# A change to a kernel

A Trainium2 kernel in raw Bass. Each change is traced through the code before it is run; then its result is given, and at the end why.

## The inputs

From the reference program:

~~~python
D_MODEL = 1024
BATCH = 1
SEQ = 1024
DEPTH = 1
D_LRU = 1024
LRU_HEADS = 16
LRU_BW = D_LRU // LRU_HEADS
RG_C = 8.0
CONV_K = 4
D_SSD = 1024
SSD_HEAD_DIM = 64
SSD_HEADS = D_SSD // SSD_HEAD_DIM
SSD_GROUPS = 4
SSD_STATE = 128
SSD_CHUNK = 128
SSD_CONV_DIM = D_SSD + 2 * SSD_GROUPS * SSD_STATE
D_MIX = D_LRU + D_SSD
IN_COLS = 2 * D_LRU + D_SSD + SSD_CONV_DIM + SSD_HEADS
MOE_GROUPS = 4
EXPERTS_PER_GROUP = 8
N_EXPERTS = MOE_GROUPS * EXPERTS_PER_GROUP
TOP_K = 2
D_EXPERT = 512
MOE_BLOCK = 128
EPS = 1e-6
kernel_name = "hybrid_rglru_ssd_hmoe_trunk"
~~~

The reference program's inputs, by name, type and shape:

~~~text
x: float32 [1, 1024, 1024]
norm_mix: float32 [1, 1024]
w_in: float32 [1, 1024, 5136]
lru_conv_w: float32 [1, 4, 1024]
lru_conv_b: float32 [1, 1024]
lru_wa: float32 [1, 16, 64, 64]
lru_ba: float32 [1, 16, 64]
lru_wx: float32 [1, 16, 64, 64]
lru_bx: float32 [1, 16, 64]
lru_lambda: float32 [1, 1024]
lru_norm: float32 [1, 1024]
ssd_conv_w: float32 [1, 4, 2048]
ssd_conv_b: float32 [1, 2048]
ssd_dt_bias: float32 [1, 16]
ssd_a_log: float32 [1, 16]
ssd_d: float32 [1, 16]
ssd_norm: float32 [1, 1024]
w_out: float32 [1, 2048, 1024]
norm_ffn: float32 [1, 1024]
w_coarse: float32 [1, 1024, 4]
b_coarse: float32 [1, 4]
w_fine: float32 [1, 4, 1024, 8]
b_fine: float32 [1, 4, 8]
w_gate: float32 [1, 32, 1024, 512]
w_up: float32 [1, 32, 1024, 512]
w_down: float32 [1, 32, 512, 1024]
final_norm: float32 [1024]
~~~

## The kernel

This version passes the check below. Parts that the changes do not touch are left out, as marked.

~~~python
from contextlib import ExitStack
import numpy as np
import concourse.bass as bass
from concourse import mybir
F32 = mybir.dt.float32
F32R = mybir.dt.float32r
I32 = mybir.dt.int32
ALU = mybir.AluOpType
ACT = mybir.ActivationFunctionType
AX_X = mybir.AxisListType.X
P = 128
D = 1024
SEQ = 1024
KT = D // P
TT = SEQ // P
# ... lines 16 to 20 left out
NE = MG * EG
# ... lines 22 to 39 left out
CH = KT + DE // P
KD = DE // P
HL = 6
# ... lines 43 to 51 left out
class Steps:
    def __init__(self, eng, sem):
        self.eng, self.sem, self.done, self.turn = eng, sem, 0, None
    def link(self, ins):
        ins.then_inc(self.sem, 1)
        self.done += 1
        self.eng.wait_ge(self.sem, self.done if self.turn is None else self.turn + self.done)
    def begin(self, i, per):
        self.turn, self.first, self.per = i * per, self.done, per
    def end(self, trips):
        assert self.done - self.first == self.per, (self.done - self.first, self.per)
        self.turn, self.done = None, self.first + trips * self.per
def link(eng, ins, sem, value):
    ins.then_inc(sem, 1)
    eng.wait_ge(sem, value)
# ... lines 67 to 69 left out
def overflow_blocks(eng, n_over, body):
    def some(lo, hi):
        with eng.Fori(lo, hi) as o:
# ... lines 73 to 77 left out
def build(nc, a):
    with ExitStack() as ctx:
# ... lines 80 to 88 left out
        ps = ctx.enter_context(nc.psum_tensor("ps", [P, 8, 512], F32))
# ... lines 90 to 93 left out
        ones = sb("ones", [P, P])
# ... lines 95 to 168 left out
        XB, YB, SGH = sb("XB", [P, D]), sb("YB", [P, D]), sb("SGH", [P, 2 * DE])
# ... lines 170 to 174 left out
        XBS = [XB[:, :], late[:, 7, :]]
        ring_gu = sb("ring_gu", [P, KT, D])
        split_c = sb("split_c", [P, 6, D], F32R)
        stay = sb("stay", [P, 4864])
        ring = [ring_gu[:, j, :] if j < KT else ring_dn[:, j - KT, :] for j in range(CH)]
        parts = [t[:, n, :] for t, m in ((split_a, 2), (split_b, 4), (split_c, 6))
                 for n in range(m)]
        WH, WL = parts[0::2], parts[1::2]
# ... lines 183 to 185 left out
        def sems(*names):
            return [sem(n) for n in names]
        const_in, more_in, late_in = sems("const_in", "more_in", "late_in")
        x_in = [sem(f"x_in{t}") for t in range(TT)]
        act_step, dve_step, pool_step = sems("act_step", "dve_step", "pool_step")
        par_done, ones_ready, dg_ready, nm_mm = sems(
            "par_done", "ones_ready", "dg_ready", "nm_mm")
        dev_ready, xn_ready, xt_ready, xh_ready, xl_ready = sems(
            "dev_ready", "xn_ready", "xt_ready", "xh_ready", "xl_ready")
        vr_ready, vt_mm, acs_mm, row_mm, sp_arg, sp_exp, dt_ready, scr_out = sems(
            "vr_ready", "vt_mm", "acs_mm", "row_mm", "sp_arg", "sp_exp", "dt_ready", "scr_out")
        g_in = [sem(f"g_in{k}") for k in range(RAW)]
        g_lo, g_used = sems("g_lo", "g_used")
        tap_x, cv_x, silu_x = sems("tap_x", "cv_x", "silu_x")
        z_act, z_out, tap_u, u_ready, wblk_in, gt_mm, gate_act = sems(
            "z_act", "z_out", "tap_u", "u_ready", "wblk_in", "gt_mm", "gate_act")
        a2_act, m2_ready, sq_act, lru_done, g_act, lru_g, hr_out, sq_l, accl = sems(
            "a2_act", "m2_ready", "sq_act", "lru_done", "g_act", "lru_g", "hr_out", "sq_l",
            "accl")
        l_in = sems("l_in0", "l_in1")
        ea_in = sem("ea_in")
        xp_mm, ts_mm, st_mm, yo_mm, y_mm = sems("xp_mm", "ts_mm", "st_mm", "yo_mm", "y_mm")
        xw_ready, xdt_ready, bt_ready, sm_ready, diff_ready, e_ready, m_ready = sems(
            "xw_ready", "xdt_ready", "bt_ready", "sm_ready", "diff_ready", "e_ready",
            "m_ready")
        yo_used, st_upd, xd_ready, yt_done, comb = sems(
            "yo_used", "st_upd", "xd_ready", "yt_done", "comb")
        hrt_in = [None] + [sem(f"hrt_in{p}") for p in range(1, KT - 1)]
        z_in = sems("z_in0", "z_in1", "z_in2")
        ylh_act, yll_done, yz, sqs, accs, ysh_act, ysl_done = sems(
            "ylh_act", "yll_done", "yz", "sqs", "accs", "ysh_act", "ysl_done")
        pass_mm, last_mm, evac, x2_done, ss_mm, devo = sems(
            "pass_mm", "last_mm", "evac", "x2_done", "ss_mm", "devo")
        h2_ready = sem("h2_ready")
        h2_out = [sem("h2_out0"), sem("h2_out1")]
        lg_mm, lg_done = sems("lg_mm", "lg_done")
        def tiles_of(region):
            at = [0]
            def tile(*dims):
                n = int(np.prod(dims))
                t = region[:, at[0]:at[0] + n]
                at[0] += n
                assert at[0] <= region.shape[1]
                if len(dims) == 2:
                    return t.rearrange("p (a b) -> p a b", b=dims[1])
                if len(dims) == 3:
                    return t.rearrange("p (a b c) -> p a b c", b=dims[1], c=dims[2])
                return t
            return tile
        tile = tiles_of(stay[:, 1024:2048])
        r_M = tile(TT, 2, NE)
        r_rk, r_rid = tile(TT, 2), tile(TT, 2)
        r_cmax, r_m = tile(TT), [tile(TT), tile(TT)]
        r_pos4, r_oh, r_pm = tile(MG), tile(MG), tile(4)
        r_fo, r_f, r_f2, r_pos8, r_o = tile(MG, EG), tile(EG), tile(EG), tile(EG), tile(EG)
        r_sum, r_pre = [tile(NE), tile(NE)], [tile(NE), tile(NE)]
        r_hit = tile(2, NE)
        tile = tiles_of(ring_gu[:, KT - 1, :])
        r_A = [tile(2, P), tile(2, P)]
        r_B = [tile(2, 2, NE), tile(2, 2, NE)]
# ... lines 246 to 252 stand in the diff
        wr_ready, tr0_mm, tr1_mm, x2t0, x2t1 = sems(
            "wr_ready", "tr0_mm", "tr1_mm", "x2t0", "x2t1")
# ... lines 255 to 261 stand in the diff
            sem, ("hi_made", "lo_made", "ch_used", "xb_mm", "xt_hi", "xt_lo", "sg_act",
                  "hid_ready"))
        hidt_mm, ht_hi, ht_lo, yb_act, y_out = map(
            sem, ("hidt_mm", "ht_hi", "ht_lo", "yb_act", "y_out"))
        YL = [(late if t < 3 else ring_gu)[:, 2 * (t % 3):2 * (t % 3) + 2, :]
              for t in range(TT - 2)]
        YL += [ring_dn[:, 0:2, :], ring_dn[:, 2:4, :]]
        FSQ = late[:, 6, :]
        x3_ready, dev3, inv3, scaled, o_early, o_ready, out_done = map(
# ... lines 271 to 278 left out
        s3 = lambda t, n=P: t.rearrange("p (a n) -> p a n", n=n)
# ... lines 280 to 283 left out
        def _(sp):
# ... lines 285 to 402 left out
                    sp.dma_start(nrow, a["nrow"].partition_broadcast(P)).then_inc(late_in, 16)
            sp.wait_ge(pass_mm, 16)
            for j in range(KT - 1):
                sp.dma_start(ring[j], a["moe"][j]).then_inc(wch_in[j], 16)
            for t in range(TT):
                sp.wait_ge(h2_ready, t + 1)
                sp.dma_start(h2_d[P * t:P * (t + 1), :], H2[t % 2]).then_inc(h2_out[t % 2], 16)
            sp.wait_ge(last_mm, TT)
# ... lines 411 to 416 stand in the diff
                    "a p n -> p (a n)")).then_inc(wch_in[j], 16)
            for j in range(KT):
                sp.wait_ge(lo_made, j + 1)
                sp.dma_start(ring[j], a["moe"][CH + j]).then_inc(wch_in[j], 16)
            with sp.Fori(2, NE) as e:
                for j in range(KT):
                    sp.wait_ge(lo_made, e * CH + (GU_AT - CH + j + 1))
                    load(j, e)
                for j in range(KT, CH):
                    sp.wait_ge(lo_made, e * CH + (DN_AT - 2 * CH + j + 1))
                    load(j, e - 1)
            for j in range(KT, CH):
                sp.wait_ge(lo_made, (NE - 1) * CH + DN_AT - CH + j + 1)
                sp.dma_start(ring[j], a["moe"][(NE - 1) * CH + j]).then_inc(wch_in[j], 16)
            sp.wait_ge(ov_ready, 1)
            n_over = sp.value_load(over_i[0:1, 15:16], min_val=0, max_val=MAX_OVER)
            def overflow_block(o):
                e = sp.value_load(over_i[0:1, bass.ds(o, 1)], min_val=0, max_val=NE - 1)
                for j in range(CH):
                    sp.wait_ge(lo_made, o * CH + (OVER_AT - CH + 1 + j))
# ... lines 437 to 450 left out
        def _(pe):
# ... lines 452 to 470 left out
            for h in range(2):
                mm = pe.matmul(ps[:, 6 + h, :], ones[:, :], DG[:, h * 512:(h + 1) * 512],
# ... lines 473 to 488 left out
            for j in range(2 * KT):
# ... lines 490 to 498 left out
                elif j == 2:
# ... lines 500 to 502 left out
                    pe.matmul(ps[:, 5, NS:2 * NS], ones[:, :], sv["s"][:, 0:NS], start=True,
# ... lines 504 to 613 left out
            def sums(acc, bank):
                for t in range(TT):
                    mm = pe.matmul(ps[:, bank, t:t + 1], acc[:, t * P:(t + 1) * P],
                                   ones[:, 0:1], start=True, stop=True)
# ... lines 618 to 656 left out
            def last_quarter(t, q):
# ... lines 658 to 663 left out
                if q == 3:
                    mm.then_inc(last_mm, 1)
            def turn_x2(t, half):
                if half == 0:
                    wait(pe, x2t0, t)
                else:
                    pe.wait_ge(x2_done, t + 1)
                    wait(pe, x2t1, t)
                for k in range(4):
                    col = (4 * half + k) * P
                    mm = pe.transpose(ps[:, 4 + half, k * P:(k + 1) * P],
                                      X2[:, t, col:col + P], ident[:, :])
                mm.then_inc(tr1_mm if half else tr0_mm, 1)
# ... lines 677 to 687 left out
            def ranks(t):
                pe.wait_ge(rk_in, t + 1)
                if t < TT - 1:
                    wait(pe, ab_in, t)
                else:
                    pe.wait_ge(x2_done, TT)
                out = ps[:, rank_bank(t), 0:NE]
                mm = pe.matmul(out, above, r_sum[t % 2], start=True, stop=(t == 0))
                if t > 0:
                    mm = pe.matmul(out, ones[:, :], r_pre[t % 2], start=False, stop=True)
                mm.then_inc(rk_mm, 1)
            def table(t):
                pe.wait_ge(ab_in, t + 1)
                for k in range(2):
                    mm = pe.matmul(ps[:, 7, 0:2 * NE], r_A[t % 2][:, k, :],
                                   r_B[t % 2][:, k, :, :].rearrange("p q e -> p (q e)"),
                                   start=(t == 0 and k == 0), stop=(t == TT - 1 and k == 1))
                mm.then_inc(tab_used, 1)
            pe.wait_ge(evac, 3 * TT)
            pe.wait_ge(late_in, 48)
            for k in range(KT):
                mm = pe.transpose(ps[:, 2 + k // 4, (k % 4) * P:(k % 4 + 1) * P],
                                  nrow[:, k * P:(k + 1) * P], ident[:, :])
            mm.then_inc(nm_mm, 1)
            for t in range(TT):
                if t >= 2:
                    pe.wait_ge(x2_done, t - 1)
# ... lines 715 to 742 stand in the diff
                for n in range(2 * TT):
                    mm = pe.matmul(ps[:, 7, 2 * NE:3 * NE], r_A2[:, n, :],
                                   r_B2[:, n, :, :].rearrange("p q e -> p (q e)"),
                                   start=(n == 0), stop=(n == 2 * TT - 1))
                mm.then_inc(ov_mm, 1)
            def turn_rows(buf, loads):
                pe.wait_ge(xb_in[buf], loads * 16)
                for k in range(KT):
                    mm = pe.transpose(ps[:, 2 + k // 4, (k % 4) * P:(k % 4 + 1) * P],
                                      XBS[buf][:, k * P:(k + 1) * P], ident[:, :])
                mm.then_inc(xb_mm, 1)
            def split_product(bank, hi, lo, k, at, slot, last):
                pe.wait_ge(lo_made, at + 1)
                rows = slice(k * P, (k + 1) * P)
                for n, (x, w) in enumerate(((hi, WH), (hi, WL), (lo, WH))):
                    for h in range(2):
                        mm = pe.matmul(ps[:, bank + h, :], x[:, rows],
                                       w[slot % HL][:, h * 512:(h + 1) * 512],
# ... lines 761 to 770 left out
                for k in range(KD):
                    split_product(5, HTH, HTL, k, at + k, slot + k, k == KD - 1)
            def turn_hidden(b):
                pe.wait_ge(hid_ready, b + 1)
                for k in range(KD):
                    mm = pe.transpose(ps[:, 4, k * P:(k + 1) * P], HID[:, k * P:(k + 1) * P],
                                      ident[:, :])
                mm.then_inc(hidt_mm, 1)
# ... lines 779 to 785 stand in the diff
                turn_rows(buf, loads)
# ... lines 787 to 792 stand in the diff
            down(NE - 1, DN_LAST, DN_LAST)
            n_over = pe.value_load(over_i[0:1, 15:16], min_val=0, max_val=MAX_OVER)
            def overflow_block(o):
                gate_up(o + NE, o * CH + OVER_AT, 0)
                turn_hidden(o + NE)
                turn_rows(0, o + (NE // 2 + 2))
                down(o + NE, o * CH + (OVER_AT + KT), KT)
            overflow_blocks(pe, n_over, overflow_block)
        @block.scalar
        def _(act):
# ... lines 803 to 805 left out
            def squares(t):
# ... lines 807 to 809 left out
                act.activation(stat[:, 1, t:t + 1], stat[:, 0, t:t + 1], ACT.Sqrt,
                               bias=eps[:, 0:1], scale=1.0 / D).then_inc(dev_ready, 1)
            def upper(t):
                act.wait_ge(xt_ready, t + 1)
                act.activation(XH[:, :, t * P:(t + 1) * P], s3(pair(2 * (t % 2))), ACT.Copy
# ... lines 815 to 821 left out
            link(act, act.activation(VR, pair(4)[0:NH, :], ACT.Copy), vr_ready, 1)
            act.wait_ge(more_in, 32)
            st.link(act.activation(hrow[:, 1, :], hrow[:, 1, :], ACT.Exp))
            def conv_tile(j):
                act.wait_ge(g_used, AT["xbc", j] + 2)
                link(act, act.activation(xb(j), pair(2 * (j % 2)), ACT.Identity,
                                         bias=param("ssd_cb", j),
                                         scale=param("ssd_cw", 48 + j)), tap_x, j + 1)
# ... lines 830 to 844 left out
            link(act, act.activation(ACS, pair(6)[0:NH, :], ACT.Copy), sp_exp, 5)
# ... lines 846 to 858 left out
            def decay_exp(c):
                for q in range(2):
                    act.wait_ge(diff_ready, 2 * c + q + 1)
                    st.link(act.activation(LQ[q], LQ[q], ACT.Relu, scale=-1.0))
                    act.activation(LQ[q], LQ[q], ACT.Exp, scale=-1.0).then_inc(e_ready, 1)
            def lru_gates(i):
                one = slice(i, i + 1)
                wait(act, lru_g, i)
                for n, g in enumerate((0, 1) if i < Z_LAST else (1, 0)):
# ... lines 868 to 870 left out
                    link(act, act.activation(TI if g else TR, pair(y_bank(i) if g else 6),
                                             ACT.Tanh, bias=prep[:, g, one], scale=0.5),
                         gate_act, 2 * i + n + 1)
                wait(act, accl, i)
                st.link(act.activation(AA, TR, ACT.Exp, bias=prep[:, 2, one],
                                       scale=prep[:, 2, one]))
                st.link(act.activation(TR, TR, ACT.Tanh, bias=prep[:, 3, one],
                                       scale=prep[:, 3, one]))
# ... lines 879 to 883 left out
            def weigh_lru(p):
# ... lines 885 to 891 left out
                act.activation(YLH[:, p, :], HRT[p] if k < KT - 2 else HRR[k % 2], ACT.Copy,
                               scale=param("lru_norm", k)).then_inc(ylh_act, 1)
            def turned_b(i):
                act.wait_ge(ts_mm, i + 1)
                wait(act, st_mm, i)
                act.activation(BT.rearrange("p g n -> p (g n)"), ps[:, 6, :], ACT.Copy
                               ).then_inc(bt_ready, 1)
            def lru_tap(i):
                act.wait_ge(g_used, AT["u", i] + 2)
                wait(act, hr_out, 16 * (i - 1))
                act.activation(HRR[i % 2], pair(y_bank(i)), ACT.Identity,
                               bias=param("lru_cb", i), scale=param("lru_cw", 24 + i)
# ... lines 904 to 926 left out
            def deviation(part, bank, count):
                act.wait_ge(ss_mm, count)
                act.activation(stat[:, 3, part], ps[:, bank, 0:TT], ACT.Sqrt, bias=eps[:, 0:1],
                               scale=1.0 / D).then_inc(devo, 1)
            deviation(slice(0, TT), 7, 1)
            weigh_lru(3)
            for k in range(KT):
# ... lines 934 to 938 left out
                act.activation(YSH[:, k, :], XBX[:, k, :], ACT.Copy,
                               scale=param("ssd_norm", k)).then_inc(ysh_act, 1)
# ... lines 941 to 943 left out
            def turned_x2(t, half):
                act.wait_ge(tr1_mm if half else tr0_mm, t + 1)
                wait(act, lg_mm, t)
                act.activation(H2T[:, 4 * half:4 * half + 4, :], s3(ps[:, 4 + half, :]),
                               ACT.Copy).then_inc(x2t1 if half else x2t0, 1)
            for t in range(TT):
# ... lines 950 to 953 left out
                link(act, act.activation(stat[:, 1, t:t + 1], stat[:, 0, t:t + 1], ACT.Sqrt,
                                         bias=eps[:, 0:1], scale=1.0 / D), dev_ready,
                     TT + t + 1)
                turned_x2(t, 1)
            def to_hi(j, b, at, slot):
                act.wait_ge(wch_in[j], b * 16 + 16)
                if not (isinstance(at, int) and at < HL):
                    act.wait_ge(ch_used, at + (1 - HL))
                act.activation(WH[slot % HL], ring[j], ACT.Copy).then_inc(hi_made, 1)
# ... lines 963 to 967 left out
            def rows_hi(b):
                act.wait_ge(xb_mm, b + 1)
                act.activation(XTH[:, :], pair(2), ACT.Copy).then_inc(xt_hi, 1)
            def hidden_hi(b):
                act.wait_ge(hidt_mm, b + 1)
                act.activation(HTH[:, :], ps[:, 4, :], ACT.Copy).then_inc(ht_hi, 1)
            def rows_out(b, used):
                act.wait_ge(ch_used, used)
# ... lines 976 to 981 stand in the diff
                to_hi(j, 0, j, j)
            act.wait_ge(rt_arg, 1)
            link(act, act.activation(r_exp, r_exp, ACT.Exp), rt_exp, 1)
            act.wait_ge(h2_out[1], 16 * TT // 2)
            rows_hi(0)
            for j in range(HL, KT):
                to_hi(j, 0, j, j)
            gates(0, KT)
# ... lines 990 to 993 left out
            def turn(b, last):
                for j in range(KT // 2, KT):
                    to_hi(j, b, b * CH + (GU_AT + j), GU_AT + j)
                for j in range(KT, CH):
                    to_hi(j, b - 1, b * CH + (DN_AT - CH + j), DN_AT - CH + j)
                gates(b, b * CH + (GU_AT + KT))
                rows_hi(b + 1)
                if not last:
                    for j in range(KT // 2):
                        to_hi(j, b + 1, b * CH + (CH + GU_AT + j), GU_AT + j)
                else:
                    for j in range(KT, CH):
                        to_hi(j, b, DN_LAST - KT + j, DN_LAST - KT + j)
                hidden_hi(b)
                rows_out(b - 1, b * CH + DN_AT)
            turn(1, False)
            with act.Fori(2, NE - 1) as b:
                turn(b, False)
            turn(NE - 1, True)
            n_over = act.value_load(over_i[0:1, 15:16], min_val=0, max_val=MAX_OVER)
            def overflow_block(o):
                for j in range(HL):
                    to_hi(j, o + NE, o * CH + (OVER_AT + j), j)
                rows_out(o + (NE - 1), o * CH + OVER_AT)
                for j in range(HL, KT):
# ... lines 1019 to 1026 left out
            for t in range(TT):
# ... lines 1028 to 1030 left out
                if t % 4 == 3:
                    half = slice(t - 3, t + 1)
                    link(act, act.activation(stat[:, 5, half], stat[:, 4, half], ACT.Sqrt,
                                             bias=eps[:, 0:1], scale=1.0 / D), dev3, t // 4 + 1)
                if t == 3:
                    act.wait_ge(inv3, 1)
                if 3 <= t < 7:
                    act.activation(X2[:, t - 3, :], X2[:, t - 3, :], ACT.Copy,
                                   scale=stat[:, 6, t - 3:t - 2]).then_inc(scaled, 1)
        @block.vector
        def _(dve):
# ... lines 1042 to 1044 left out
            link(dve, dve.memset(ones[:, :], 1.0), ones_ready, 1)
            dve.wait_ge(const_in, 32)
            link(dve, dve.tensor_tensor(
                s3(DG), ident[:, :].unsqueeze(1).to_broadcast([P, KT, P]),
                pv[:, PV["norm_mix"]:PV["norm_mix"] + KT].unsqueeze(2).to_broadcast([P, KT, P]),
                ALU.mult), dg_ready, 1)
            def lower(t):
                dve.wait_ge(xh_ready, t + 1)
                cols = slice(t * P, (t + 1) * P)
                dve.tensor_tensor(XL[:, :, cols], s3(pair(2 * (t % 2))),
                                  XH[:, :, cols].bitcast(F32), ALU.subtract
# ... lines 1056 to 1068 left out
            def softplus_tail(v, e, s, s2, p, out):
                st.link(dve.tensor_scalar(s, e, 2.0, None, ALU.add))
# ... lines 1071 to 1074 left out
                for n in (13, 11, 9, 7, 5, 3):
                    st.link(dve.scalar_tensor_tensor(p, p, 1.0 / n, s2, ALU.add, ALU.mult))
                st.link(dve.scalar_tensor_tensor(p, p, 1.0, s, ALU.add, ALU.mult))
                st.link(dve.tensor_scalar(p, p, 2.0, None, ALU.mult))
                st.link(dve.scalar_tensor_tensor(out, v, 0.0, p, ALU.max, ALU.add))
# ... lines 1080 to 1085 left out
            def conv_taps(acc, bank, w, done, count):
                for back in (1, 2, 3):
                    ins = dve.scalar_tensor_tensor(
                        acc[:, back:], pair(bank)[:, 0:SEQ - back], w(3 - back), acc[:, back:],
                        ALU.mult, ALU.add)
# ... lines 1091 to 1101 left out
            st.link(dve.tensor_tensor(
                th(sv["v"][:, 0:NS]), th(ps[:, 4, 0:NS]),
                hrow[:, 0, :].unsqueeze(1).to_broadcast([P, TT, NH]), ALU.add))
# ... lines 1105 to 1109 left out
            link(dve, dve.scalar_tensor_tensor(
                th(sv["s"][:, 0:NS]), th(dt), -1.0,
                hrow[:, 1, :].unsqueeze(1).to_broadcast([P, TT, NH]), ALU.mult, ALU.mult),
# ... lines 1113 to 1123 left out
            link(dve, dve.tensor_tensor(by_head(sv["p"][:, 0:NS]), by_head(ps[:, 5, NS:2 * NS]),
                                        by_half(colv[:, 0, :, :]), ALU.subtract), sp_arg, 4)
# ... lines 1126 to 1131 left out
            def combine(c, bank):
# ... lines 1133 to 1135 left out
                if c == 0:
                    link(dve, dve.tensor_tensor(y, s3(pair(bank)), y, ALU.add), yt_done, 1)
                    return
                link(dve, dve.tensor_tensor(EAB, s3(pair(bank)), EAB, ALU.add), yt_done, c + 1)
                link(dve, dve.tensor_tensor(y, EAB, y, ALU.add), comb, c)
            def lru_scan(i):
                hr = HRR[i % 2]
                dve.wait_ge(a2_act, i + 1)
                link(dve, dve.scalar_tensor_tensor(A2, A2, 1.0, TR, ALU.add, ALU.mult),
                     m2_ready, i + 1)
                st.link(dve.scalar_tensor_tensor(TI, TI, 1.0, hr, ALU.add, ALU.mult))
                dve.wait_ge(sq_act, i + 1)
                st.link(dve.scalar_tensor_tensor(TI, TI, 0.5, A2, ALU.mult, ALU.mult))
                link(dve, dve.tensor_tensor_scan(hr, AA, TI, 0.0, ALU.mult, ALU.add),
# ... lines 1150 to 1152 left out
            def per_head(table):
                return table.unsqueeze(2).to_broadcast([P, NH, HD])
            def chunk(c):
                dve.wait_ge(xp_mm, c + 1)
                wait(dve, y_mm, c)
                xt = s3(pair(4), HD)
                dve.tensor_tensor(s3(XDT, HD), xt, per_head(colv[:, 1, c, :]), ALU.mult
                                  ).then_inc(xdt_ready, 1)
                if c < TT - 1:
                    wait(dve, st_mm, c)
                    dve.tensor_tensor(s3(XW, HD), xt, per_head(colv[:, 2, c, :]), ALU.mult
                                      ).then_inc(xw_ready, 1)
                dve.wait_ge(ts_mm, c + 1)
                link(dve, dve.tensor_tensor(SM, s3(ps[:, 7, :]), tri[:, :].unsqueeze(1)
                                            .to_broadcast([P, NG, P]), ALU.mult),
                     sm_ready, c + 1)
                for q in range(2):
                    dve.wait_ge(e_ready, 2 * c + q + 1)
                    half = LQ[q].rearrange("p (g k) l -> p g k l", g=NG)
                    dve.tensor_tensor(half, half, SM.unsqueeze(2).to_broadcast([P, NG, 2, P]),
                                      ALU.mult).then_inc(m_ready, 1)
            def state(c):
                if c >= 1:
                    dve.wait_ge(yo_mm, c)
                    dve.wait_ge(ea_in, 32 * c)
                    link(dve, dve.tensor_tensor(EAB, s3(pair(6)), EAB, ALU.mult), yo_used, c)
# ... lines 1179 to 1184 left out
                st.link(dve.tensor_tensor(s3(STATE, HD), s3(STATE, HD),
                                          per_head(decb[:, c, :]), ALU.mult))
                link(dve, dve.tensor_tensor(STATE, STATE, pair(4), ALU.add), st_upd, c + 1)
            def weigh_lru(p):
# ... lines 1189 to 1194 left out
                dve.scalar_tensor_tensor(YLL[p], HRT[p] if k < KT - 2 else HRR[k % 2],
                                         param("lru_norm", k), YLH[:, p, :].bitcast(F32),
                                         ALU.mult, ALU.subtract).then_inc(yll_done, 1)
# ... lines 1198 to 1232 left out
            for k in range(KT):
# ... lines 1234 to 1238 left out
                dve.scalar_tensor_tensor(YSL[:, k, :], XBX[:, k, :], param("ssd_norm", k),
                                         YSH[:, k, :].bitcast(F32), ALU.mult, ALU.subtract
                                         ).then_inc(ysl_done, 1)
            def reduce(out, vals, op):
                st.link(dve.tensor_reduce(out, vals, AX_X, op))
            def first_max(vals, w, mx, pos, out):
                reduce(mx, vals, ALU.max)
                st.link(dve.scalar_tensor_tensor(pos, vals, mx, falling[:, 0:w], ALU.is_equal,
                                                 ALU.mult))
                reduce(r_pm[:, 0:1], pos, ALU.max)
                st.link(dve.tensor_scalar(out, pos, r_pm[:, 0:1], None, ALU.is_equal))
            by_group = lambda v: v.rearrange("p (g e) -> p g e", e=EG)
            def chosen(t, k):
                st.link(dve.tensor_tensor(by_group(r_M[:, t, k, :]),
                                          r_oh.unsqueeze(2).to_broadcast([P, MG, EG]),
                                          r_o.unsqueeze(1).to_broadcast([P, MG, EG]), ALU.mult))
            def first_choice(t):
                lg = LG[:, t, :]
                dve.wait_ge(lg_mm, t + 1)
                link(dve, dve.scalar_tensor_tensor(
                    lg, ps[:, 3 if t % 2 else 6, 0:NR], stat[:, 2, t:t + 1], nrow[:, 2 * D:],
                    ALU.mult, ALU.add), lg_done, t + 1)
                first_max(lg[:, 0:MG], MG, r_cmax[:, t:t + 1], r_pos4, r_oh)
                st.link(dve.tensor_tensor(r_fo, by_group(lg[:, MG:NR]),
                                          r_oh.unsqueeze(2).to_broadcast([P, MG, EG]), ALU.mult))
                reduce(r_f, r_fo.rearrange("p g e -> p e g"), ALU.add)
                first_max(r_f, EG, r_m[0][:, t:t + 1], r_pos8, r_o)
            def second_choice(t):
                chosen(t, 0)
                st.link(dve.scalar_tensor_tensor(r_f2, r_o, -1e30, r_f, ALU.mult, ALU.add))
                first_max(r_f2, EG, r_m[1][:, t:t + 1], r_pos8, r_o)
                chosen(t, 1)
                wait(dve, rk_mm, t)
                link(dve, dve.tensor_tensor(r_sum[t % 2], r_M[:, t, 0, :], r_M[:, t, 1, :],
                                            ALU.add), rk_in, t + 1)
                if t == 0:
                    ins = dve.tensor_copy(r_pre[1], r_sum[0])
                else:
# ... lines 1277 to 1282 stand in the diff
                    dve.tensor_scalar(B[:, k, 0, :], r_M[:, t, k, :], r_rid[:, t, k:k + 1], None,
                                      ALU.mult)
                dve.tensor_scalar(B[:, :, 1, :], r_M[:, t, :, :], r_rid[:, t, 0:1], None,
                                  ALU.mult)
            def placed(t):
                dve.wait_ge(rk_mm, t + 1)
                st.link(dve.tensor_tensor(
                    r_hit, r_M[:, t, :, :], ps[:, rank_bank(t), 0:NE].unsqueeze(1).to_broadcast(
                        [P, 2, NE]), ALU.mult))
                reduce(r_rk[:, t, :], r_hit, ALU.add)
                link(dve, dve.tensor_tensor(
                    r_A[t % 2], iota.unsqueeze(1).to_broadcast([P, 2, P]),
                    r_rk[:, t, :].unsqueeze(2).to_broadcast([P, 2, P]), ALU.is_equal),
                    ab_in, t + 1)
            for m in range(3 * TT):
# ... lines 1298 to 1308 left out
                dve.scalar_tensor_tensor(x2, ps[:, t, :], stat[:, 4, part + t:part + t + 1], x2,
                                         ALU.mult, ALU.add).then_inc(evac, 1)
            dve.wait_ge(late_in, 48)
            dve.wait_ge(nm_mm, 2)
            link(dve, dve.tensor_tensor(wr, wr, s3(pair(2))[:, :, 0:1].to_broadcast([P, KT, NR]),
                                        ALU.mult), wr_ready, 1)
            st.link(dve.tensor_scalar(r_rid, rowid1.rearrange("p (k t) -> p t k", k=2),
                                      -8193.0, None, ALU.add))
# ... lines 1317 to 1329 stand in the diff
                    dve.wait_ge(h2_out[t % 2], 16 * (t // 2))
# ... lines 1331 to 1341 stand in the diff
                tab_i[:, :, 0:NE], ps[:, 7, 0:2 * NE].rearrange("p (q e) -> p q e", q=2), 8192.0,
                None, ALU.add), tab_ready, 1)
            b3 = lambda t, w: t.unsqueeze(2).to_broadcast([P, TT, w])
            dve.tensor_tensor(r_exp[:, 0:TT * MG].rearrange("p (t g) -> p t g", g=MG),
                              LG[:, :, 0:MG], b3(r_cmax, MG), ALU.subtract)
            link(dve, dve.tensor_tensor(r_exp[:, TT * MG:], r_m[1], r_m[0], ALU.subtract),
                 rt_arg, 1)
            def multiples(vals, op, out):
# ... lines 1350 to 1369 stand in the diff
                dve.tensor_tensor(r_A2, iota.unsqueeze(1).to_broadcast([P, n, P]), bn(r_slot, P),
                                  ALU.is_equal)
                st.link(dve.tensor_tensor(r_B2[:, :, 1, :], iota[:, 1:17].unsqueeze(1)
                                          .to_broadcast([P, n, 16]), bn(r_blk, 16),
                                          ALU.is_equal))
                st.link(dve.tensor_tensor(r_B2[:, :, 0, :], r_B2[:, :, 1, :],
                                          bn(flat(r_rid), 16), ALU.mult))
                by_token = r_B2[:, :, 1, :].rearrange("p (t k) e -> p t k e", k=2)
                link(dve, dve.tensor_tensor(by_token, by_token, r_rid[:, :, 0:1].unsqueeze(3)
                                            .to_broadcast([P, TT, 2, 16]), ALU.mult), ov_in, 1)
            def overflow_table():
                dve.wait_ge(rt_exp, 1)
                reduce(r_gw, r_exp[:, 0:TT * MG].rearrange("p (t g) -> p t g", g=MG), ALU.add)
                st.link(dve.scalar_tensor_tensor(r_w1, r_exp[:, TT * MG:], 1.0, r_gw, ALU.add,
                                                 ALU.mult))
                st.link(dve.reciprocal(wts[:, 0, :], r_w1))
                st.link(dve.tensor_tensor(wts[:, 1, :], wts[:, 0, :], r_exp[:, TT * MG:],
                                          ALU.mult))
                st.link(dve.tensor_tensor(r_ge, iota[:, 0:16].unsqueeze(2).to_broadcast(
                    [P, 16, NE]), r_oinc.unsqueeze(1).to_broadcast([P, 16, NE]), ALU.is_ge))
                reduce(over[:, :], r_ge, ALU.add)
                st.link(dve.tensor_scalar(over[:, :], over[:, :], NE - 1.0, None, ALU.min))
                st.link(dve.tensor_copy(over[:, 15:16], r_oinc[:, NE - 1:NE]))
                st.link(dve.tensor_copy(over_i[:, :], over[:, :]))
                dve.wait_ge(ov_mm, 1)
                link(dve, dve.tensor_scalar(
                    tab_i[:, :, NE:NBLK], ps[:, 7, 2 * NE:3 * NE].rearrange(
                        "p (q e) -> p q e", q=2), 8192.0, None, ALU.add), ov_ready, 1)
            def to_lo(j, at, slot):
                dve.wait_ge(hi_made, at + 1)
                dve.tensor_tensor(WL[slot % HL], ring[j], WH[slot % HL].bitcast(F32),
                                  ALU.subtract).then_inc(lo_made, 1)
            def hidden(b):
                dve.wait_ge(sg_act, b + 1)
                dve.tensor_tensor(HID, SG, ps[:, 1, :], ALU.mult).then_inc(hid_ready, 1)
            def rows_lo(b):
                dve.wait_ge(xt_hi, b + 1)
                dve.tensor_tensor(XTL[:, :], pair(2), XTH[:, :].bitcast(F32),
                                  ALU.subtract).then_inc(xt_lo, 1)
            def hidden_lo(b):
# ... lines 1410 to 1426 stand in the diff
                for j in range(KT, CH):
                    to_lo(j, b * CH + (DN_AT - CH + j), DN_AT - CH + j)
                hidden(b)
                rows_lo(b + 1)
                if not last:
                    for j in range(KT // 2):
                        to_lo(j, b * CH + (CH + GU_AT + j), GU_AT + j)
                else:
# ... lines 1435 to 1441 stand in the diff
            def overflow_block(o):
                for j in range(KT):
                    to_lo(j, o * CH + (OVER_AT + j), j)
                for j in range(KT, CH):
                    to_lo(j, o * CH + (OVER_AT + j), j)
                hidden(o + NE)
                hidden_lo(o + NE)
                rows_lo(o + (NE + 1))
            overflow_blocks(dve, n_over, overflow_block)
            for t in range(TT):
                dve.wait_ge(x_in[t], 16 * 3)
                for k in range(2):
                    ins = dve.scalar_tensor_tensor(X2[:, t, :], YL[t][:, k, :],
                                                   wts[:, k, t:t + 1], X2[:, t, :],
                                                   ALU.mult, ALU.add)
# ... lines 1457 to 1470 left out
        def _(pool):
            st = Steps(pool, pool_step)
            one = ones[:, 0:1]
            def split(at):
# ... lines 1475 to 1493 left out
                st.link(pool.tensor_tensor(hi, raw[:, r, :], one.to_broadcast([P, GR]),
                                           ALU.mult))
                pool.tensor_tensor(lo, raw[:, r, :], hi.bitcast(F32), ALU.subtract
                                   ).then_inc(g_lo, 1)
            def decays(c, q):
                pool.wait_ge(l_in[q], 16 * (c + 1))
                pool.tensor_tensor(LQ[q], LQ[q], colv[:, 0, c, KT * q:KT * (q + 1)].unsqueeze(2)
                                   .to_broadcast([P, KT, P]), ALU.subtract
                                   ).then_inc(diff_ready, 1)
            def skip_term(c):
                pool.wait_ge(xp_mm, c + 1)
                y = XBX[:, :, chunk_of(c)]
                pool.tensor_tensor(y, y, pv[:, PV["ssd_d"]:PV["ssd_d"] + KT].unsqueeze(2)
                                   .to_broadcast([P, KT, P]), ALU.mult).then_inc(xd_ready, 1)
            def add_squares(acc, part, first, ready, done, count):
                pool.wait_ge(ready, count)
                if first:
                    ins = pool.tensor_tensor(acc, part, one.to_broadcast([P, D]), ALU.mult)
                else:
                    ins = pool.tensor_tensor(acc, acc, part, ALU.add)
# ... lines 1514 to 1526 left out
                    add_squares(ACCL, AA, i == 1, sq_l, accl, i)
                for n in range(3, 6):
                    split(at + n)
            add_squares(ACCL, AA, False, sq_l, accl, 8)
            for m in range(2, N_W):
                split(N_GR + m)
                k = m - 2
                if k < KT:
# ... lines 1535 to 1550 stand in the diff
                wait(pool, xb_mm, turned)
                st.link(pool.tensor_copy(idx_g[:, buf:buf + 1], tab_i[:, 1, bass.ds(b, 1)]))
                pool.tensor_tensor(pad[:, 0:1], one, one, ALU.mult)
                pool.indirect_dma_start(
                    out=XBS[buf], out_offset=None, in_=h2_d,
                    in_offset=bass.IndirectOffsetOnAxis(ap=idx_g[:, buf:buf + 1], axis=0),
                    bounds_check=SEQ - 1, oob_is_err=False).then_inc(xb_in[buf], 16)
            def scatter(b):
                pool.wait_ge(yb_act, b + 1)
                wait(pool, y_out, b * 16)
                st.link(pool.tensor_copy(idx_s[:, :], tab_i[:, 0, bass.ds(b, 1)]))
                pool.tensor_tensor(pad[:, 1:2], one, one, ALU.mult)
                pool.indirect_dma_start(
                    out=y_d, out_offset=bass.IndirectOffsetOnAxis(ap=idx_s[:, 0:1], axis=0),
                    in_=YB[:, :], in_offset=None, bounds_check=2 * SEQ - 1,
# ... lines 1566 to 1573 stand in the diff
            scatter(0)
            pool.wait_ge(ov_ready, 1)
            with pool.Fori(1, NE // 2 - 1) as i:
                st.begin(i - 1, 4)
                gather(i * 2 + 3, 1, i * 2 + 2)
                scatter(i * 2 - 1)
                gather(i * 2 + 4, 0, i * 2 + 3)
                scatter(i * 2)
            st.end(NE // 2 - 2)
# ... lines 1583 to 1592 left out
            st.turn, st.done = n_over * 2, links
            scatter(n_over + (NE - 1))
            st.turn = None
# ... lines 1596 to 1656 left out
~~~

## The check

Each version is built for the chip and then run in the instruction-level simulator with its race detector on. The run must end, and the outputs must be finite and agree with the reference within bounds. A version can fail by a data race, a semaphore race, a deadlock, NaN or inf, wrong values, a read of memory that it has not written, or a refusal by the build. The simulator fills memory that was never written with NaN and refuses most reads of bytes that still belong to an earlier tile. The race detector takes semaphore waits and drains, with what follows from them, as order. Queue order serves between TensorE's matmuls and transposes, except in the row-tile case below; on another engine it does not order a compute instruction's write after an earlier compute instruction's read, whatever the distance. It also counts as data races, when nothing orders them, two engines on one PSUM bank and 32-partition quadrant, reads included; two matmuls from different row tiles of one tiling mode into one bank and quadrant; and two Pool instructions in which different Q7 cores both read or both write the same 16 partitions, the cores being counted from each operand's start partition. A wait on an engine's compute instruction covers its earlier compute instructions. Most reads of SBUF or PSUM bytes last written under another tensor's name are refused, padding included.

## Change 1, to the kernel above

~~~diff
--- before.py
+++ after.py
@@ -246,7 +246,7 @@
         tile = tiles_of(late[:, 0:7, :].rearrange("p a n -> p (a n)"))
         r_exp, r_gw, r_w1 = tile(TT * (MG + 1)), tile(TT), tile(TT)
         r_tmp = tile(TT, 2, NE)
-        r_nov, r_oinc, r_ost = tile(NE), tile(NE), tile(NE)
+        r_cnt, r_nov, r_oinc, r_ost = tile(NE), tile(NE), tile(NE), tile(NE)
         r_J, r_slot, r_os, r_g, r_blk = (tile(2 * TT) for _ in range(5))
         r_A2, r_B2 = tile(2 * TT, P), tile(2 * TT, 2, 16)
         r_ge = tile(16, NE)
@@ -255,7 +255,7 @@
         rt_arg, rt_exp, rk_in, rk_mm, cnt_mm, ab_in, tab_used, tab_ready = sems(
             "rt_arg", "rt_exp", "rk_in", "rk_mm", "cnt_mm", "ab_in", "tab_used", "tab_ready")
         rank_bank = lambda t: 2 if t < TT - 1 else 0
-        ov_in, ov_mm, ov_ready = sems("ov_in", "ov_mm", "ov_ready")
+        ov_in, ov_mm, ov_ready, xb_zero = sems("ov_in", "ov_mm", "ov_ready", "xb_zero")
         wch_in = [sem(f"wch_in{j}") for j in range(CH)]
         xb_in = [sem("xb_in0"), sem("xb_in1")]
         hi_made, lo_made, ch_used, xb_mm, xt_hi, xt_lo, sg_act, hid_ready = map(
@@ -411,6 +411,7 @@
             for j in range(KT, CH):
                 sp.dma_start(ring[j], a["moe"][j]).then_inc(wch_in[j], 16)
             sp.wait_ge(tab_ready, 1)
+            sp.wait_ge(xb_in[0], 16)
             sp.dma_start(ring[KT - 1], a["moe"][KT - 1]).then_inc(wch_in[KT - 1], 16)
             def load(j, e):
                 sp.dma_start(ring[j], a["moe"][bass.ds(e * CH + j, 1)].rearrange(
@@ -715,28 +716,28 @@
                 last_quarter(t, 0)
                 if t >= 1:
                     turn_x2(t - 1, 1)
-                turn_x2(t, 0)
-                if t >= 2:
-                    ranks(t - 2)
                 last_quarter(t, 1)
                 if t >= 1:
                     if t == 1:
                         pe.wait_ge(wr_ready, 1)
                     logits(t - 1, 0)
                     logits(t - 1, 1)
+                turn_x2(t, 0)
                 last_quarter(t, 2)
+                if t >= 2:
+                    ranks(t - 2)
                 if t >= 3:
                     table(t - 3)
                 last_quarter(t, 3)
+            ranks(TT - 2)
+            table(TT - 3)
             logits(TT - 1, 0)
             turn_x2(TT - 1, 1)
             logits(TT - 1, 1)
-            ranks(TT - 2)
-            table(TT - 3)
-            table(TT - 2)
             ranks(TT - 1)
             pe.matmul(ps[:, 1, 0:NE], ones[:, :], r_pre[0], start=True, stop=True
                       ).then_inc(cnt_mm, 1)
+            table(TT - 2)
             table(TT - 1)
             def overflow_table():
                 pe.wait_ge(ov_in, 1)
@@ -779,7 +780,6 @@
             turn_rows(0, 1)
             gate_up(0, 0, 0)
             turn_rows(1, 1)
-            overflow_table()
             turn_hidden(0)
             def turn(b, buf, loads):
                 gate_up(b, b * CH + GU_AT, GU_AT)
@@ -787,6 +787,7 @@
                 down(b - 1, b * CH + DN_AT - CH + KT, DN_AT - CH + KT)
                 turn_hidden(b)
             turn(1, 0, 2)
+            overflow_table()
             with pe.Fori(1, NE // 2) as i:
                 turn(i * 2, 1, i + 1)
                 turn(i * 2 + 1, 0, i + 2)
@@ -976,6 +977,9 @@
                 wait(act, y_out, b * 16)
                 act.activation(YB[:, :], pair(5), ACT.Copy).then_inc(yb_act, 1)
             act.wait_ge(last_mm, TT)
+            for buf in range(2):
+                act.activation(s3(XBS[buf]), ones[:, :].unsqueeze(1).to_broadcast([P, KT, P]),
+                               ACT.Copy, scale=0.0).then_inc(xb_zero, 1)
             for j in range(HL):
                 if j == HL - 1:
                     act.wait_ge(h2_out[0], 16 * TT // 2)
@@ -1277,6 +1281,7 @@
                     ins = dve.tensor_tensor(r_pre[(t + 1) % 2], r_pre[t % 2], r_sum[t % 2],
                                             ALU.add)
                 st.link(ins)
+            def addends(t):
                 wait(dve, tab_used, t - 1)
                 B = r_B[t % 2]
                 for k in range(2):
@@ -1317,13 +1322,18 @@
             for t in range(TT):
                 if t >= 1:
                     first_choice(t - 1)
+                    second_choice(t - 1)
                 x2 = X2[:, t, 512:D]
                 dve.wait_ge(last_mm, t + 1)
                 link(dve, dve.scalar_tensor_tensor(x2, ps[:, t % 2, :],
                                                    stat[:, 4, TT + t:TT + t + 1],
                                                    x2, ALU.mult, ALU.add), x2_done, t + 1)
                 if t >= 1:
-                    second_choice(t - 1)
+                    addends(t - 1)
+                if t >= 2:
+                    placed(t - 2)
+                if t == TT - 1:
+                    placed(t - 1)
                 dve.wait_ge(dev_ready, TT + t + 1)
                 st.link(dve.reciprocal(stat[:, 2, t:t + 1], stat[:, 1, t:t + 1]))
                 if t >= 2:
@@ -1331,11 +1341,9 @@
                 link(dve, dve.scalar_tensor_tensor(H2[t % 2], X2[:, t, :], stat[:, 2, t:t + 1],
                                                    nrow[:, 0:D], ALU.mult, ALU.mult),
                      h2_ready, t + 1)
-                if t >= 2:
-                    placed(t - 2)
             first_choice(TT - 1)
             second_choice(TT - 1)
-            placed(TT - 2)
+            addends(TT - 1)
             placed(TT - 1)
             dve.wait_ge(tab_used, TT)
             link(dve, dve.tensor_scalar(
@@ -1350,20 +1358,22 @@
                 st.link(dve.tensor_scalar(out, vals, float(P), None, op))
                 for m in range(2, TT):
                     st.link(dve.scalar_tensor_tensor(out, vals, float(P * m), out, op, ALU.add))
+            dve.wait_ge(cnt_mm, 1)
+            dve.tensor_copy(r_cnt, ps[:, 1, 0:NE])
             flat = lambda t: t.rearrange("p t k -> p (t k)")
-            dve.wait_ge(cnt_mm, 1)
-            multiples(ps[:, 1, 0:NE], ALU.is_gt, r_nov)
-            st.link(dve.tensor_tensor_scan(r_oinc, ones[:, 0:NE], r_nov, 0.0, ALU.mult, ALU.add))
-            st.link(dve.tensor_tensor(r_ost, r_oinc, r_nov, ALU.subtract))
-            multiples(flat(r_rk), ALU.is_ge, r_J)
-            st.link(dve.scalar_tensor_tensor(r_slot, r_J, -float(P), flat(r_rk), ALU.mult,
-                                             ALU.add))
-            st.link(dve.tensor_tensor(r_tmp, r_M, r_ost.unsqueeze(1).unsqueeze(1).to_broadcast(
-                [P, TT, 2, NE]), ALU.mult))
-            reduce(r_os, r_tmp.rearrange("p t k e -> p (t k) e"), ALU.add)
-            st.link(dve.tensor_tensor(r_os, r_os, r_J, ALU.add))
-            st.link(dve.tensor_scalar(r_g, r_J, 0.0, None, ALU.is_gt))
-            st.link(dve.tensor_tensor(r_blk, r_os, r_g, ALU.mult))
+            def overflow_counts():
+                multiples(r_cnt, ALU.is_gt, r_nov)
+                st.link(dve.tensor_tensor_scan(r_oinc, ones[:, 0:NE], r_nov, 0.0, ALU.mult, ALU.add))
+                st.link(dve.tensor_tensor(r_ost, r_oinc, r_nov, ALU.subtract))
+                multiples(flat(r_rk), ALU.is_ge, r_J)
+                st.link(dve.scalar_tensor_tensor(r_slot, r_J, -float(P), flat(r_rk), ALU.mult,
+                                                 ALU.add))
+                st.link(dve.tensor_tensor(r_tmp, r_M, r_ost.unsqueeze(1).unsqueeze(1).to_broadcast(
+                    [P, TT, 2, NE]), ALU.mult))
+                reduce(r_os, r_tmp.rearrange("p t k e -> p (t k) e"), ALU.add)
+                st.link(dve.tensor_tensor(r_os, r_os, r_J, ALU.add))
+                st.link(dve.tensor_scalar(r_g, r_J, 0.0, None, ALU.is_gt))
+                st.link(dve.tensor_tensor(r_blk, r_os, r_g, ALU.mult))
             def overflow_rows():
                 n = 2 * TT
                 bn = lambda t, w: t.unsqueeze(2).to_broadcast([P, n, w])
@@ -1410,17 +1420,20 @@
                 dve.wait_ge(ht_hi, b + 1)
                 dve.tensor_tensor(HTL[:, :], ps[:, 4, :], HTH[:, :].bitcast(F32),
                                   ALU.subtract).then_inc(ht_lo, 1)
+            for j in range(HL):
+                if j == HL - 1:
+                    dve.wait_ge(h2_out[1], 16 * TT // 2)
+                to_lo(j, j, j)
             rows_lo(0)
-            overflow_rows()
-            dve.wait_ge(lo_made, HL)
+            overflow_counts()
             for j in range(HL, KT):
                 to_lo(j, j, j)
+            overflow_rows()
             hidden(0)
             rows_lo(1)
             for j in range(KT // 2):
                 to_lo(j, CH + GU_AT + j, GU_AT + j)
             hidden_lo(0)
-            overflow_table()
             def turn(b, last):
                 for j in range(KT // 2, KT):
                     to_lo(j, b * CH + (GU_AT + j), GU_AT + j)
@@ -1435,7 +1448,9 @@
                     for j in range(KT, CH):
                         to_lo(j, DN_LAST - KT + j, DN_LAST - KT + j)
                 hidden_lo(b)
-            with dve.Fori(1, NE - 1) as b:
+            turn(1, False)
+            overflow_table()
+            with dve.Fori(2, NE - 1) as b:
                 turn(b, False)
             turn(NE - 1, True)
             n_over = dve.value_load(over_i[0:1, 15:16], min_val=0, max_val=MAX_OVER)
@@ -1535,16 +1550,8 @@
                     if k == 0:
                         pool.wait_ge(yll_done, 1)
                     add_squares(ACCS, ZB[k % 3] if k < KT - 1 else TI, k == 0, sqs, accs, k + 1)
-            def to_lo(j):
-                pool.wait_ge(hi_made, j + 1)
-                pool.tensor_tensor(WL[j], ring[j], WH[j].bitcast(F32), ALU.subtract
-                                   ).then_inc(lo_made, 1)
-            pool.wait_ge(last_mm, TT)
-            st.link(pool.memset(XBS[0], 0.0))
-            st.link(pool.memset(XBS[1], 0.0))
-            for j in range(HL // 2):
-                to_lo(j)
             pool.wait_ge(tab_ready, 1)
+            pool.wait_ge(xb_zero, 2)
             pool.wait_ge(h2_out[0], 16 * TT // 2)
             pool.wait_ge(h2_out[1], 16 * TT // 2)
             def gather(b, buf, turned):
@@ -1566,8 +1573,6 @@
                     oob_is_err=False).then_inc(y_out, 16)
             for b in range(2):
                 gather(b, b, 0)
-            for j in range(HL // 2, HL):
-                to_lo(j)
             for b in range(2, 4):
                 gather(b, b % 2, b - 1)
             gather(4, 0, 3)
~~~

### Trace

1. Hunks in order, what each touches.
 - `r_cnt` adds 32 floats to the `late[:, 0:7, :]` carve.
 - Semaphore `xb_zero` is added.
 - sp: `sp.wait_ge(xb_in[0], 16)` before the load of `ring[KT - 1]`.
 - pe, X2 loop: `turn_x2(t, 0)` follows the logits, and `ranks(t - 2)` follows quarter 2.
 - pe, tail: ranks(6), table(5), logits, ranks(7), the count matmul on `r_pre[0]` into bank 1, then table(6) and table(7).
 - pe: `overflow_table()` moves after `turn(1, 0, 2)`.
 - act: zeroes both `XBS` buffers and increments `xb_zero`.
 - dve: `second_choice` loses `addends`. In the loop `second_choice(t - 1)` precedes `x2_done`, then come `addends(t - 1)`, `placed(t - 2)`, and at t = 7 also `placed(6)`.
 - dve: `tensor_copy(r_cnt, ps[:, 1, 0:NE])`, with the arithmetic deferred into `overflow_counts()`.
 - dve: takes over `to_lo` for slots 0..5. Overflow pieces move, and turn 1 is peeled.
 - pool: memsets and `to_lo` go; `pool.wait_ge(xb_zero, 2)` arrives.

2. Space of the carve, in floats: 40+8+8 = 56, r_tmp 512 gives 568, four NE tiles 696, five of 16 give 776, r_A2 2048 gives 2824, r_B2 512 gives 3336, r_ge 512 gives 3848. The region holds 7168, so it fits.

3. Can sp's new wait deadlock or be met by another increment? Gather 0 needs `tab_ready`, `xb_zero` 2 and both `h2_out`. The h2 DMAs are issued by sp before this wait, and act reaches the zeroing after `last_mm` 8. None needs `ring[7]`. Gather 2, the next on `xb_in[0]`, waits for `xb_mm`, which pe raises only after `xb_in[0]` has reached 16. Any value of 16 or more therefore includes gather 0. Closed.

4. Act zeroing: `ones` [P,128] broadcast to [P,8,128], Copy with scale 0.0, gives finite zeros of the right shape. Each activation increments `xb_zero`, and pool waits for 2 before `indirect_dma_start`. The write is ordered before the gathers.

5. Does the X2 loop deadlock? Take t = 4.
 - pe: turn_x2(3,1) needs `x2_done` 4, given by dve trip 3. logits(3) need act's copies of tile 3, whose transposes are issued. turn_x2(4,0) needs `x2t0` 4, given.
 - pe: ranks(2) needs `rk_in` 3 (second_choice(2), dve trip 3) and `ab_in` 2 (placed(1), trip 3). table(1) needs `ab_in` 2, given.
 - dve trip 4: first_choice(3) needs `lg_mm` 4. second_choice(3) needs `rk_mm` 3, which ranks(2) raises after quarter 2 without waiting on dve trip 4. x2 needs `last_mm` 5. addends(3) needs `tab_used` 2, from table(1). placed(2) needs `rk_mm` 3.
 - First trips: at t = 1 the rank and table waits are trivial, and at t = 2 ranks(0) needs `rk_in` 1 from trip 1.
 No cycle.

6. Last trip: dve t = 7 runs second_choice(6) (`rk_mm` 6 from ranks(5)), x2_done 8, addends(6) (`tab_used` 5 from table(4)), placed(5), placed(6). placed(6) needs `rk_mm` 7 from ranks(6), which needs `rk_in` 7 and `ab_in` 6, both given. Then table(5) raises `tab_used` to 6, which addends(7) wants. `r_A[0]`, rewritten by placed(6), was last read by table(4), covered by `tab_used` 5. This closes.

7. The count matmul: who orders `r_pre[0]`? At t = 7 second_choice runs `link(dve, ... r_sum[t % 2] ..., rk_in, t + 1)`, which raises `rk_in` to 8. Only afterwards does it issue `tensor_tensor(r_pre[(t + 1) % 2], r_pre[t % 2], r_sum[t % 2], ALU.add)`, with (7+1)%2 = 0. So the final total is written to `r_pre[0]` after `rk_in` 8.
 pe: ranks(7) takes the `else` branch and waits for `rk_in` 8 and `x2_done` 8. It reads `r_pre[1]`, written in second_choice(6), which is safe. The next instruction is `pe.matmul(ps[:, 1, 0:NE], ones[:, :], r_pre[0], ...)` with no wait of its own.

8. Does some earlier wait on pe cover that write? Before the change, table(6) stood before ranks(7) and waited for `ab_in` 7. That came from placed(6), issued after second_choice(7), so it covered the write. Now table(6) follows the matmul, and placed(6) runs in trip 7, before second_choice(7), so even `ab_in` 7 would not cover it. The pe waits in the tail are `rk_in` 7, `ab_in` 6, act's copies of X2, those inside the logits, `x2_done` 8 and `rk_in` 8. The copies depend on act and X2; lines 677 to 687, the logits, are left out, but they must complete before first_choice(7) can pass `lg_mm` 8, so no wait inside them can cover second_choice(7). Nothing orders the `r_pre[0]` write (dve) before the read (pe). This is a data race on every schedule. If the read comes early, the count would omit tile 7.

9. Bank 1 for that matmul: dve read it for x2 at t = 7, covered by `x2_done` 8. The copy out waits for `cnt_mm` 1. Bank order is sound.

10. `r_cnt`: `dve.tensor_copy(r_cnt, ps[:, 1, 0:NE])` carries no increment. `overflow_counts` reads it first in `multiples`. Between them dve waits on `hi_made`, `h2_out[1]` and `xt_hi`. `hi_made` up to 6 comes from act with no dve dependency after the copy. `xt_hi` 1 comes from `xb_mm` 1, from gather 0, from `tab_ready`, all raised without the copy. The Trainium skill's VectorE page says the pipeline drain does not make a same-engine read-after-write safe and names a semaphore or one intervening DVE op as removing the measured stale read. Seven operations intervene here, so silicon would likely read right, but the detector counts only waits and drains, so this is a second unordered pair.

11. dve's `to_lo` for slots 0..5: `hi_made` j+1 follows `wch_in[j]`, so ring data is present. Slot 5 waits for `h2_out[1]`, matching act's `h2_out[0]` wait for `WH[5]`; the `H2` definition is left out. `lo_made` is now raised by dve alone, in order. `overflow_rows` raises `ov_in` before pe reaches the moved `overflow_table`, and dve's turn 1 precedes its wait for `ov_mm`, while pe's turn 1 needs nothing from it. No deadlock.

12. Weighing: the pair on `r_pre[0]` between dve and pe is met first and does not depend on timing, since no wait joins the two. The `r_cnt` pair comes later and is of the same kind. Deadlock, space and operand checks closed. Forecast: the race detector stops the run with a data race on `r_pre[0]`.

Verdict before the run: it fails with a data race (chance of passing: 4 in 100).

### Result

The version failed with a data race.

~~~text
RaceCondition: Single-core race (core 0)
READ(stay) without proper synchronization with prior op WRITE(stay) which is DVE instruction #518, but this READ is only synchronized with DVE instructions through #517.
Prior Instruction I-7813 : DVE TensorTensor wait:S[rk_in]>=8 out=[dt.float32@stay_set+1732:[[4864, 128], [1, 32]]] in=[dt.float32@stay_set+1764:[[4864, 128], [1, 32]], dt.float32@stay_set+1700:[[4864, 128], [1, 32]]] op=AluOpType.add  update:S[dve_step]++1
Current Instruction I-4725 :  PE Matmult out=[dt.float32@ps_set+512:[[4096, 128], [1, 32]]] in=[dt.float32@stay_set+1732:[[4864, 128], [1, 32]], dt.float32@ones_set:[[128, 128], [1, 128]]] start_tensor_calc=True stop_tensor_calc=True tile_size=(128, 128) tile_position=(0, 0)  update:S[cnt_mm]++1
~~~

## Trying a fix

Steps 7 and 8 found this. DVE #518 is second_choice(7)'s add into `r_pre[0]` (offset 1732), issued after `rk_in` 8; the PE matmul raising `cnt_mm` is covered only through #517, the `r_sum` add. Step 10's unlinked `r_cnt` copy is mended too.

~~~diff
--- before.py
+++ after.py
@@ -736,8 +736,8 @@
             logits(TT - 1, 1)
             ranks(TT - 1)
+            table(TT - 2)
+            table(TT - 1)
             pe.matmul(ps[:, 1, 0:NE], ones[:, :], r_pre[0], start=True, stop=True
                       ).then_inc(cnt_mm, 1)
-            table(TT - 2)
-            table(TT - 1)
             def overflow_table():
                 pe.wait_ge(ov_in, 1)
@@ -1360,5 +1360,5 @@
                     st.link(dve.scalar_tensor_tensor(out, vals, float(P * m), out, op, ALU.add))
             dve.wait_ge(cnt_mm, 1)
-            dve.tensor_copy(r_cnt, ps[:, 1, 0:NE])
+            st.link(dve.tensor_copy(r_cnt, ps[:, 1, 0:NE]))
             flat = lambda t: t.rearrange("p t k -> p (t k)")
             def overflow_counts():
~~~

table(7) waits for `ab_in` 8, raised by placed(7) after second_choice(7), so that wait covers the `r_pre[0]` write. placed(7) needs only `rk_mm` 8, already issued, and dve asks for `cnt_mm` after `tab_used` 8, so no cycle forms. The linked copy adds one dve step outside any counted loop, and `lo_made` then orders it before bank 1 is reused. The remaining risk is act's zeroing of `late[:, 7, :]`, whose earlier users are left out. Chance of passing: 85 in 100.

The patched version passed the check.

The run confirms both hunks together, in the simulator only, as the patched version was not run on a chip. The moved matmul cures the race but gives up its chance to run ahead of the last two tables. The link on the `r_cnt` copy, tested by no run alone, is not proven necessary. The pass also closes, for the check, the doubt over `late[:, 7, :]`.

## Why change 1 failed

The deciding rule is the check's: a wait on an engine's compute instruction covers that instruction and the engine's earlier compute instructions, not the next. Before the change, the wait in `table(TT - 2)`, ahead of the matmul, gave that cover. The overview page of the Trainium skill calls unsynchronised access by independent engines a real hazard. A chip could read a stale prefix and miscount overflow blocks, depending on timing (not run).

The trace in hindsight. The forecast of the data race was right, and steps 7 and 8 decided it.

Step 8 is false in "the count would omit tile 7". `r_pre[0]` was last written by the tile-5 choice, so an early read holds tiles 0 to 5 and omits tiles 6 and 7.

Step 10's unlinked copy is not named by the message. The patched version links it; whether the checker would have stopped there is not run. The pass settles the deadlock, space and operand doubts of steps 2 to 6 and 11 in the simulator. Step 8 rested on the left-out logits lines, closing them by `lg_mm`, and step 11 left the `H2` definition open.

To carry over. When an instruction without its own wait is moved past others that have waits, recompute which producer instruction each remaining wait reaches, especially where the producer signals before its last write. Moving the instruction that raises the semaphore changes that coverage too.
